# A change to a kernel

A Trainium2 kernel in raw Bass. Each change is traced through the code before it is run; then its result is given, and at the end why.

## The inputs

From the reference program:

~~~python
D_MODEL = 2048
BATCH = 1
SEQ = 256
DEPTH = 2
N_MEM = 256
EPS = 1e-6
SC_WIDTH = 1024
SC_KERNEL = 3
SSD_HEADS = 32
SSD_HEAD_DIM = 64
SSD_WIDTH = SSD_HEADS * SSD_HEAD_DIM
SSD_STATE = 128
SSD_GROUPS = 4
SSD_CONV = 4
SSD_CHUNK = 128
SSD_CONV_DIM = SSD_WIDTH + 2 * SSD_GROUPS * SSD_STATE
DT_MIN = 0.001
DT_MAX = 0.1
MLA_HEADS = 16
MLA_Q_RANK = 768
MLA_KV_RANK = 512
MLA_NOPE = 128
MLA_ROPE = 64
MLA_V = 128
MLA_WIDTH = MLA_HEADS * MLA_V
ROPE_THETA = 10000.0
Q_BLOCK = 128
MEM_HEADS = 4
MEM_HEAD_DIM = 128
MEM_WIDTH = MEM_HEADS * MEM_HEAD_DIM
EVEN_SPLITS = (SC_WIDTH, SC_WIDTH, SC_WIDTH, SC_WIDTH,
               SSD_WIDTH, SSD_CONV_DIM, SSD_HEADS, MEM_WIDTH, MEM_WIDTH)
EVEN_IN = sum(EVEN_SPLITS)
EVEN_OUT = SC_WIDTH + SSD_WIDTH + MEM_WIDTH
ODD_SPLITS = (MLA_Q_RANK, MLA_KV_RANK, MLA_ROPE, MLA_WIDTH, MEM_WIDTH, MEM_WIDTH)
ODD_IN = sum(ODD_SPLITS)
ODD_OUT = MLA_WIDTH + MEM_WIDTH
DEPTH_2 = 1
CHUNK = 64
N_MIXERS = 4
D_FF = 4 * D_MODEL
LRU_C = 8.0
def setup_inputs(seed=0):
    out = dict(first_inputs(seed))
    for name, value in second_inputs(seed + 1).items():
        if name != "x":
            out[name + "_2"] = value
    return out
def setup_inputs(seed=0):
    import zlib
    import numpy as np
    out = dict(_drawn_inputs(seed))
    spreads = {}
    factors = {'mem_norm_w': 8.0,
     'ssd_conv_b': 4.463,
     'norm1_w': 4.374,
     'mla_q_norm_w': 8.0,
     'mla_kv_norm_w': 6.811,
     'norm2_2': 3.304,
     'final_norm_2': 2.883,
     'ret_gn_gain_2': 5.112}
    for name, (base, spread) in spreads.items():
        noise = np.random.default_rng([zlib.crc32(name.encode()), seed]).standard_normal(out[name].shape)
        drawn = base * np.exp(spread * noise) if base else spread * noise
        out[name] = __import__('jax').numpy.asarray(drawn.astype(out[name].dtype))
    for name, factor in factors.items():
        out[name] = (out[name] * factor).astype(out[name].dtype)
    return out
~~~

## The kernel

This version passes the check below. Parts that the changes do not touch are left out, as marked.

~~~python
from contextlib import ExitStack
import numpy as np
import concourse.bass as bass
from concourse import mybir
P = 128
T = 256
D = 2048
EPS = 1e-6
AHEAD = 2
HALF = 8
F32 = mybir.dt.float32
F32R = mybir.dt.float32r
# ... lines 13 to 21 left out
LOG_EXP, EXP_TANH = "natural_log_exp_and_others", "exp_and_others"
# ... lines 23 to 42 left out
VEC = {}
# ... lines 44 to 48 left out
    VEC[_name] = (_at, _at + _n)
    _at += _n
NVEC = _at
CONST = {}
# ... lines 53 to 57 left out
class Count:
    def __init__(self, first, per=0, i=0):
        self.first, self.per, self.i = first, per, i
    def __call__(self, j, lead=0):
        return self.i * self.per + (self.first + j + lead)
    def slot(self, j, n):
        assert self.per % n == 0
        return (self.first + j) % n
    def half(self, j, h, lead=0):
        return self.i * (2 * self.per) + (2 * (self.first + j) + h + 1 + lead)
    def filled(self, j):
        assert self.per % 4 == 0
        return self.i * (self.per * 4) + 16 * ((self.first + j) // 4 + 1)
def build(nc, streams, w_dt, vecs, consts, mla_mask, ret_tab, ret_decay, pos, x, mem, out):
    ctx = ExitStack()
    with ctx:
# ... lines 74 to 77 left out
        NB = 2
# ... lines 79 to 81 left out
        hs = sb("hs", [P, 16, 2, T], F32R)
        ys = sb("ys", [P, 20, 2, T], F32R)
        lat = sb("lat", [P, 10, 2, T], F32R)
        xT = sb("xT", [P, 16, T])
        kv = sb("kv", [P, 2048])
# ... lines 87 to 89 left out
        vec = sb("vec", [P, NVEC])
        con = sb("con", [P, NCONST])
        GEN = 4610
        gen = sb("gen", [P, GEN])
        pj = ctx.enter_context(nc.psum_tensor("pj", [P, 2, 512], F32))
        mx = ctx.enter_context(nc.psum_tensor("mx", [P, 6, 512], F32))
# ... lines 96 to 98 left out
        ident, ones, upto, after = (con[:, CONST[n][0]:CONST[n][1]] for n in ("ident", "ones", "upto", "after"))
        keys = kv[:, 0:1024].rearrange("p (n t) -> p n t", n=4)
        values = kv[:, 1024:2048].rearrange("p (m c) -> p m c", m=2)
        xflat = xT[:].rearrange("p a b -> p (a b)")
        def V(name, k=0):
            a = VEC[name][0] + k
            return vec[:, a:a + 1]
        def carve(start, sizes):
            views, at = [], start
            for n in sizes:
                if at < GEN and at + n > GEN:
                    at = GEN
                views.append(gen[:, at:at + n] if at + n <= GEN else xflat[:, at - GEN:at - GEN + n])
                at += n
            assert at <= GEN + 16 * T, at
            return views
# ... lines 115 to 124 left out
        def outputs(name, i=0):
            return Count(first_out[name], outs_per.get(name, len(PHASES[name][0])) if PHASES[name][1] > 1 else 0, i)
# ... lines 127 to 154 left out
        evacuated = sem("evacuated")
        names = """mem_rows0 mem_rows1 mem_rows2 mem_rows3 x_rows con_loaded vec_loaded wdt_loaded mem_squares mem_var mem_rsqrt mem_diag mem_row
            x_squares x_var x_rsqrt x_diag x_row transposed part_hi part_taken x_turned x_copied x_normed x_hi h0_ready
            keys_ready kv_spilled kv_free kv_loaded gate_tanh
            y_gate dt_split dt_raw dt_copied dt_logits dt_exp_in dt_exp dt_ready dte_logits dte_ready x_tile x_square
            x_spilled x_loaded acc_ready stat_ready var_ready rsqrt_ready h_hi h_ready conv_begun
            conv_done conv_tanh bc_ready cb_ready cb_taken brow_ready seg_rhs seg_ready decay_ready
# ... lines 162 to 168 stand in the diff
            rows_turned rows_copied gain_saved gain_loaded fin_add fin_square fin_var fin_rsqrt fin_root fin_act fin_dve
            out_done""".split()
        S = {n: sem(n) for n in names}
        block = ctx.enter_context(nc.Block())
        total_panels = p0
        def run(engine, name, body, first=0):
            n = PHASES[name][1]
            last = n - 1 if name == ORDER[-1] or name.startswith("up") else n
            if last - first == 1:
                body(first)
            else:
                with engine.Fori(first, last) as i:
                    body(i)
            if last < n:
                body(last)
        NORM = {"ssd": 0, "b_latent": 4, "kv": 5, "q": 6, "b_final": 7, "b_ret": 8, "ret_a": 9, "ret_b": 13, "b_mlp": 17}
# ... lines 185 to 203 left out
        rstd = wdt[:].rearrange("p a b -> p (a b)")[:, 0:258]
# ... lines 205 to 219 left out
        state, eqx, mo_s, xdte = r0, r1, bT, gen[:, 1032:1544]
# ... lines 221 to 223 left out
        ssq = xflat[:, 3072:4096].rearrange("p (a t) -> p a t", a=4)
        cosT, sinT, krA, krB, latr = carve(0, [256, 256, 256, 256, 2560])
        lraw = latr.rearrange("p (a t) -> p a t", a=10)
# ... lines 227 to 237 stand in the diff
        rq, t12, q_r, k_r, vt_r, sd, dec, cs_r, th_r = carve(0, [512, 512, 512, 512, 512, 384, 384, 512, 512])
        o_r = kv[:, 0:1024].rearrange("p (a t) -> p a t", a=4)
        vrow_r = kv[:, 1024:2048].rearrange("p (k c) -> p k c", k=2)
        sg_r = gen[:, 1024:2048].rearrange("p (a t) -> p a t", a=4)
        sq_r = gen[:, 0:1024].rearrange("p (a t) -> p a t", a=4)
        v_sum, v_mean = small[:, 208:210], small[:, 216:218]
        up_t = [kv[:, 256 * k:256 * k + 256] for k in range(4)]
# ... lines 245 to 291 left out
        def _(pool):
            pool.nop().then_inc(S["kv_free"], 1)
            def spill(i):
                pool.wait_ge(evacuated, outputs("mem", i)(5, 1 + NB))
                pool.wait_ge(S["keys_ready"], i * 1 + 1)
                pool.dma_start(kv_spill[i], kv[:]).then_inc(S["kv_spilled"], 16)
# ... lines 298 to 305 left out
            pool.dma_start(x_spill, xflat).then_inc(S["x_spilled"], 16)
            pool.wait_ge(S["x_spilled"], 16)
            pool.wait_ge(S["ssd_gated"], 8)
            pool.dma_start(xflat[:, 0:2048], x_spill[:, 0:2048]).then_inc(S["x_loaded"], 16)
            pool.wait_ge(S["x_loaded"], 16)
            pool.wait_ge(S["y_ssd"], 16)
            pool.dma_start(xflat[:, 2048:], x_spill[:, 2048:]).then_inc(S["x_loaded"], 16)
            pool.wait_ge(S["y_mem"], 4)
            pool.dma_start(kv[:], kv_spill[0]).then_inc(S["kv_loaded"], 16)
            pool.dma_start(pos_i, pos).then_inc(S["pos_loaded"], 16)
# ... lines 316 to 323 stand in the diff
                pool.wait_ge(evacuated, outputs("mla", i)(2, 1 + NB))
                for h in range(4):
                    a, b = 32 * h, 32 * (h ^ 1)
                    ins = nc.gpsimd.tensor_tensor(qro[a:a + 32], qr[b:b + 32], sinT[b:b + 32], ALU.mult)
                ins.then_inc(S["rope_turned"], 1)
            run(pool, "mla", mla_body)
            pool.wait_ge(S["y_mla"], 8)
            pool.dma_start(xflat[:, 2048:], x_spill[:, 2048:]).then_inc(S["x_loaded"], 16)
# ... lines 332 to 345 left out
        def _(act):
            A = nc.scalar.activation
            def split(name, i, j, h):
                it = part(name, i, j, h)
                if it:
                    c, p, s, a, b = it
                    act.wait_ge(loaded[c.slot(p, 4)], c.filled(p))
                    if h == 0 or (name in ("out0", "out1") and j % 2 == 0) or (name, j) == ("mla", 6) or (by_rows(name, j) and j != 7):
                        act.wait_ge(half_started, c.half(p - 2, h, 1))
                    w, hi, lo = weights(name, i, j + AHEAD, c, p, s, h, a, b)
                    A(hi, w, ACT.Copy).then_inc(hi_ready, 1)
            def copy_half(name, i, o, weight=1):
                c = outputs(name, i)
                act.wait_ge(output_ready, c(o, 1))
                A(half[:, c.slot(o, NB)], pj[:, c.slot(o, NB), 0:T], ACT.Copy).then_inc(half_copied, weight)
            def rows_out(name, i, r, dst, scale=1.0, sums=None):
                O = outputs(name, i)
                act.wait_ge(output_ready, O(4 + r, 1))
                A(dst, pj[:, O.slot(4 + r, NB)], ACT.Copy, scale=scale, accum_out=sums).then_inc(half_copied, 1)
                act.drain().then_inc(evacuated, 1)
            def rsqrt(k, v, y, weight=1):
                nc.scalar.preload_act_table_set(LOG_EXP)
                act.wait_ge(S["var_ready"], k)
                A(y, v, ACT.Ln)
                act.drain()
                A(y, y, ACT.Exp, scale=-0.5).then_inc(S["rsqrt_ready"], weight)
            act.dma_start(con[:], consts).then_inc(S["con_loaded"], 16)
            act.dma_start(vec[:], vecs).then_inc(S["vec_loaded"], 16)
# ... lines 374 to 455 left out
            def residual(name, ppo):
                gains, column_gain = NEXT.get(name, ([], None))
                def body(i):
                    for j in range(len(PHASES[name][0])):
# ... lines 460 to 464 left out
                        if j % ppo == ppo - 1:
# ... lines 466 to 471 left out
                            if column_gain:
                                A(hs[:, i * 4 + o, 0], xT[:, i * 4 + o], ACT.Copy,
                                  scale=dyn(column_gain, i, o)).then_inc(S["h_hi"], 1)
# ... lines 475 to 485 left out
            def ssd_body(i):
                O = outputs("ssd", i)
                M = Count(0, 1, i)
                for j in range(12):
                    if 2 <= j <= 7:
                        w = VEC["ssd_conv"][0] + 5 * (j - 2)
                        act.wait_ge(evacuated, O(j - 1, 1 + NB))
                        A(th[j % 2], cp[j % 2][:, 0:256], ACT.Identity, scale=vec[:, bass.ds(i * 30 + w, 1)],
                          bias=vec[:, bass.ds(i * 30 + (w + 4), 1)]).then_inc(S["conv_begun"], 1)
                    if 2 <= j <= 5:
                        act.wait_ge(S["seg_ready"], i * 4 + (j - 1))
                        A(em[j - 2], mx[:, 1 + j % 2], ACT.Exp).then_inc(S["decay_ready"], 1)
# ... lines 498 to 500 left out
                    if j == 5:
                        act.wait_ge(S["mem_pt"], M(0, 1))
                        A(pt_s, mx[:, 4], ACT.Copy).then_inc(S["mem_pt_copied"], 1)
                    if j == 5:
                        act.wait_ge(S["cb_ready"], i * 1 + 1)
                        A(brow, mx[:, 0, 256:384], ACT.Copy).then_inc(S["brow_ready"], 1)
                    if j == 7:
                        act.wait_ge(S["eq_logits"], i * 1 + 1)
                        A(eqx, mx[:, 2], ACT.Exp).then_inc(S["eq_ready"], 1)
                    if j >= 8:
                        act.wait_ge(evacuated, O(j - 1, 1 + NB))
                        A(sz[:, j - 8], cp[j % 2][:, 3:259], ACT.Tanh, scale=0.5).then_inc(S["z_tanh"], 1)
                    if j == 10:
                        act.wait_ge(S["state_ready"], i * 1 + 1)
                        A(state, mx[:, 5], ACT.Copy).then_inc(S["state_copied"], 1)
                    if j == 11:
                        act.wait_ge(S["ssd_gated"], i * 2 + 1)
                        A(ssq[:, 0:3], xs[:, 0:3], ACT.Square).then_inc(S["ssd_squares"], 1)
                        act.wait_ge(S["ssd_gated"], i * 2 + 2)
                        A(ssq[:, 3], xs[:, 3], ACT.Square).then_inc(S["ssd_squares"], 1)
# ... lines 521 to 527 left out
                    if j == 11:
                        nc.scalar.preload_act_table_set(EXP_TANH)
                        act.wait_ge(evacuated, O(11, 1 + NB))
                        A(th0, cv0, ACT.Tanh, scale=0.5).then_inc(S["mz_tanh"], 1)
                    split("ssd", i, j, 1)
                for n in range(4):
                    act.wait_ge(S["ssd_y"], i * 4 + n + 1)
                    A(ys[:, i * 4 + 4 + n, 0], xs[:, n], ACT.Copy).then_inc(S["y_ssd_hi"], 1)
# ... lines 536 to 538 left out
            def latent_body(i):
                for j in range(4):
                    split("latent", i, j, 0)
                    if i == 0 and j == 0:
                        rsqrt(NORM["b_latent"] + 1, nv, ny)
                    copy_half("latent", i, j)
                    split("latent", i, j, 1)
            latent_body(0)
            latent_body(1)
            act.wait_ge(S["angle_ready"], 1)
            A(sinT, ang, ACT.Sin)
# ... lines 550 to 564 stand in the diff
                for j in range(4):
                    if j == 3:
                        mem_exp(M, 2, lambda u: mx[:, u], [p_m[:, 0:512], p_m[:, 512:1024]],
# ... lines 568 to 585 stand in the diff
                        act.wait_ge(S["mla_shift"], i * 1 + 1)
                        for u in range(2):
                            for q, a, b in ((0, 0, 128), (1, 128, 384)):
                                k = 2 * u + q
                                e = s_[:, 384 * u + a:384 * u + b]
                                A(e, e, ACT.Exp, scale=MLA_SCALE, bias=pstat[:, k:k + 1],
                                  accum_out=pstat[:, 4 + k:5 + k])
                        act.drain().then_inc(S["mla_probs"], 1)
# ... lines 594 to 599 stand in the diff
                        copy_half("mla", i, j)
                    if j == 4:
                        act.wait_ge(output_ready, O(5, 1))
                        A(vrow_, pj[:, O.slot(5, NB)], ACT.Copy).then_inc(half_copied, 1)
                        act.drain().then_inc(evacuated, 1)
                    if j == 5:
                        copy_half("mla", i, 6)
                    if j == 7:
                        act.wait_ge(S["mla_pt"], i * 1 + 1)
                        A(pt_.rearrange("p (u c) -> p u c", u=2), mx[:, 3:5, 0:384],
                          ACT.Copy).then_inc(S["mla_pt_copied"], 1)
                        copy_half("mla", i, 7)
# ... lines 612 to 618 stand in the diff
                    O = outputs(name, i)
                    for j in range(12):
                        if j == 9:
                            act.wait_ge(S["ret_pv"], i * 1 + (first + 1))
                            o_psum = mx[:, 3:5].rearrange("p b c -> p (b c)")
                            A(gen[:, 0:1024], o_psum, ACT.Square).then_inc(S["ret_squares"], 1)
                            A(kv[:, 0:1024], o_psum, ACT.Copy).then_inc(S["ret_o"], 1)
                        if j >= 9:
                            n = j - 9
                            act.wait_ge(evacuated, O(j - 3, 1 + NB))
                            A(th_r[:, T * (n % 2):T * (n % 2) + T], sg_r[:, n], ACT.Tanh,
                              scale=0.5).then_inc(S["ret_tanh"], 1)
# ... lines 631 to 633 left out
                        if j == 11:
                            act.wait_ge(S["ret_gated"], i * 1 + (first + 1))
                            A(ys[:, bass.ds(i * 4, 3)][:, :, 0], o_r[:, 0:3], ACT.Copy).then_inc(S["ret_hi"], 1)
# ... lines 637 to 644 left out
                    act.wait_ge(evacuated, O(9, 1 + NB))
                    A(th_r[:, T:2 * T], sg_r[:, 3], ACT.Tanh, scale=0.5).then_inc(S["ret_tanh"], 1)
# ... lines 647 to 654 left out
            for b in range(FF_BLOCKS):
                def up_body(i, opening=False):
                    for j in range(4):
# ... lines 658 to 662 left out
                        if b == 0 and j in (1, 2):
                            act.wait_ge(S["rows_turned"], i * 2 + j)
                            A(fin_part(i, j - 1), mx[:, 1 + j], ACT.Copy).then_inc(S["rows_copied"], 1)
                def down_body(i):
                    name = f"down{b}"
                    for j in range(4):
# ... lines 669 to 671 left out
                        if j == 3:
                            act.wait_ge(output_ready, outputs(name, i)(1, 1))
                            act.nop().then_inc(half_copied, 2)
                        split(name, i, j, 1)
                    if name == LAST:
                        for r in range(2):
# ... lines 678 to 680 left out
                            if isinstance(i, int):
# ... lines 682 to 686 left out
                                A(fin[:, 4 + r:5 + r], fin[:, 4 + r:5 + r], ACT.Exp,
                                  scale=-0.5).then_inc(S["fin_rsqrt"], 1)
# ... lines 689 to 700 left out
        def _(dve):
            v = nc.vector
            TT, TS, STT = v.tensor_tensor, v.tensor_scalar, v.scalar_tensor_tensor
            def split(name, i, j, h):
                it = part(name, i, j, h)
                if it:
                    c, p, s, a, b = it
                    dve.wait_ge(hi_ready, c.half(p, h))
                    w, hi, lo = weights(name, i, j + AHEAD, c, p, s, h, a, b)
                    TT(lo, w, hi.bitcast(F32), ALU.subtract).then_inc(split_ready, 1)
            def evac(name, i, o, dst, weight=1, scale=None, via=None):
                c = outputs(name, i)
                dve.wait_ge(half_copied, c(o, 1))
                k = c.slot(o, NB)
                if scale is None:
                    TT(dst, pj[:, k, T:2 * T], half[:, k], ALU.add).then_inc(evacuated, weight)
                else:
                    via = dst if via is None else via
                    TT(via, pj[:, k, T:2 * T], half[:, k], ALU.add)
                    dve.drain()
                    TT(dst, via, scale, ALU.mult).then_inc(evacuated, weight)
            def hi_lo(dst, src):
                dve.drain()
                v.tensor_copy(dst[0], src)
                dve.drain()
                return TT(dst[1], src, dst[0].bitcast(F32), ALU.subtract)
            def newton(vv, y, t, out_, s=1.0):
                TT(t, y, y, ALU.mult)
                dve.drain()
                TT(t, t, vv, ALU.mult)
                dve.drain()
                TS(t, t, -0.5, 1.5, ALU.mult, ALU.add)
                dve.drain()
                ins = TT(out_, y, t, ALU.mult)
                dve.drain()
                return ins
            def variance(k, bank, n, vv, a=0, b=T):
                dve.wait_ge(S["stat_ready"], k)
                TS(vv, mx[:, bank, a:b], 1.0 / n, EPS, ALU.mult, ALU.add).then_inc(S["var_ready"], 1)
# ... lines 740 to 887 left out
            def residual(name, ppo, opp=1, x_all=None):
# ... lines 889 to 893 left out
                def body(i):
                    def column(gain, o):
                        return vec[:, bass.ds(i * 4 + (VEC[gain][0] + o), 1)]
                    for j in range(len(PHASES[name][0])):
# ... lines 898 to 910 left out
                        if j % ppo == ppo - 1 and gains:
# ... lines 912 to 914 left out
                            if column_gain:
                                dve.wait_ge(S["h_hi"], i * 4 + (SQ[name] + o + 1))
                                STT(out=hs[:, i * 4 + o, 1], in0=xT[:, i * 4 + o], scalar=column(column_gain, o),
                                    in1=hs[:, i * 4 + o, 0].bitcast(F32), op0=ALU.mult,
                                    op1=ALU.subtract).then_inc(S["h_ready"], 1)
# ... lines 920 to 937 left out
            def softmax_shift(M, heads, scores):
                for u in range(heads):
                    dve.wait_ge(S["mem_scores"], M(u, 1))
                    v.reduce_max(mstat[:, 4 * u:4 * u + 2], scores(u).rearrange("p (q k) -> p q k", q=2), AX.X)
                    dve.drain()
                    TS(mstat[:, 4 * u:4 * u + 2], mstat[:, 4 * u:4 * u + 2], -MEM_SCALE, None,
                       ALU.mult).then_inc(S["mem_shift"], 1)
            def softmax_scale(M, heads, probs):
                for u in range(heads):
                    dve.wait_ge(S["mem_probs"], M(u, 1))
                    v.reciprocal(mstat[:, 4 * u + 2:4 * u + 4], mstat[:, 4 * u + 2:4 * u + 4])
                    dve.drain()
                    for q in range(2):
# ... lines 951 to 966 stand in the diff
            def ssd_body(i):
                w0 = VEC["ssd_conv"][0]
                M = Count(0, 1, i)
# ... lines 970 to 982 left out
                def silu(n):
                    dve.wait_ge(S["conv_tanh"], i * 6 + (n + 1))
                    dst = (bT, cT, xs[:, 0], xs[:, 1], xs[:, 2], xs[:, 3])[n]
# ... lines 986 to 1005 left out
                for j in range(12):
# ... lines 1007 to 1016 left out
                    if j == 5:
                        dve.wait_ge(S["seg_ready"], i * 4 + 3)
                        TT(r0.rearrange("p (h d) -> p h d", h=8),
                           da[:, 1, bass.ds(i * 8, 8)].unsqueeze(2).to_broadcast([P, 8, 64]),
                           ones[:, 0:64].unsqueeze(1).to_broadcast([P, 8, 64]), ALU.mult).then_inc(S["eq_lhs"], 1)
# ... lines 1022 to 1077 left out
                dve.wait_ge(S["rsqrt_ready"], i * 1 + 1)
# ... lines 1079 to 1083 left out
                hi_lo((ys[:, i, 0], ys[:, i, 1]), cv1).then_inc(S["y_mem"], 1)
# ... lines 1085 to 1089 left out
                for n in range(4):
                    dve.wait_ge(S["y_ssd_hi"], i * 4 + n + 1)
                    TT(ys[:, i * 4 + 4 + n, 1], xs[:, n], ys[:, i * 4 + 4 + n, 0].bitcast(F32),
                       ALU.subtract).then_inc(S["y_ssd"], 1)
# ... lines 1094 to 1097 left out
            def latent_body(i):
                for j in range(4):
                    split("latent", i, j, 0)
                    if i == 0 and j == 0:
                        inverse_rms(NORM["b_latent"] + 1, 0, D, nv, ny, nt, rstd[:, 0:T])
                    evac("latent", i, j, lraw[:, i * 4 + j], scale=rstd[:, 0:T], via=(krA, krB)[j % 2])
# ... lines 1104 to 1109 stand in the diff
            TS(ang, tt_, V("inv_freq"), None, ALU.mult)
            dve.drain()
            TS(kk_, ang, float(np.float32(1 / (2 * np.pi))), 12582912.0, ALU.mult, ALU.add)
            dve.drain()
# ... lines 1114 to 1123 left out
            TS(ang, ang, pi, -pi, ALU.min, ALU.max).then_inc(S["angle_ready"], 1)
            dve.wait_ge(S["sin_ready"], 1)
            TT(cosT, cosT, cosT, ALU.mult)
            TS(sinT, sinT, V("sin_sign"), None, ALU.mult)
            dve.drain()
            TS(cosT, cosT, -2.0, 1.0, ALU.mult, ALU.add)
            dve.drain()
# ... lines 1131 to 1172 stand in the diff
                dve.wait_ge(S["mem_pv"], M(1, 1))
                STT(out=mt_m.rearrange("p (u t) -> p u t", u=2), in0=mx[:, 4:6, 0:256], scalar=0.5,
                    in1=mz_m.rearrange("p (u t) -> p u t", u=2), op0=ALU.mult, op1=ALU.mult)
# ... lines 1176 to 1183 stand in the diff
                dve.wait_ge(S["mla_tanh"], i * 1)
                STT(out=zz_, in0=zt_, scalar=1.0, in1=zz_, op0=ALU.add, op1=ALU.mult)
                dve.drain()
                dve.wait_ge(S["mla_pv"], i * 1)
                STT(out=zt_, in0=mx[:, 5], scalar=0.5, in1=zz_, op0=ALU.mult, op1=ALU.mult)
                yy = ys[:, bass.ds(i * 2 + 2, 2)]
                hi_lo((yy[:, :, 0], yy[:, :, 1]), zt_.rearrange("p (u t) -> p u t", u=2)).then_inc(S["y_mla"], 1)
            def mla_body(i, opening=False):
                for j in range(8):
                    if j == 5:
                        if not opening:
                            mla_gate(i)
                        dve.wait_ge(S["mla_scores"], i * 1 + 1)
                        TT(s3, mx[:, 0:2, 0:384], mask.unsqueeze(1).to_broadcast([P, 2, 384]), ALU.add)
                        dve.drain()
                        pm = pstat[:, 0:4].rearrange("p (u q) -> p u q", u=2)
                        v.reduce_max(pm[:, :, 0], s3[:, :, 0:128], AX.X)
                        v.reduce_max(pm[:, :, 1], s3[:, :, 128:384], AX.X)
                        dve.drain()
                        TS(pstat[:, 0:4], pstat[:, 0:4], -MLA_SCALE, None, ALU.mult).then_inc(S["mla_shift"], 1)
                    if j == 6:
                        dve.wait_ge(S["mla_probs"], i * 1 + 1)
                        v.reciprocal(pstat[:, 8:12], pstat[:, 4:8])
                        dve.drain()
                        for u in range(2):
                            for q, a, b in ((0, 0, 128), (1, 128, 384)):
                                k = 8 + 2 * u + q
# ... lines 1211 to 1216 stand in the diff
                    if j == 3:
                        evac("mla", i, 4, kn[1])
                        dve.wait_ge(S["rope_turned"], i * 1 + 1)
                        TT(qr, qr, cosT, ALU.mult)
                        dve.drain()
                        TT(qr, qr, qro, ALU.add)
                        dve.drain().then_inc(S["qk_ready"], 1)
                    elif j < 3:
                        evac("mla", i, j, (qn[0], qn[1], qr)[j])
                    elif j in (5, 7):
                        g = (j - 5) // 2
                        evac("mla", i, 6 + g, zz_[:, T * g:T * g + T], scale=rstd[:, 0:T])
                    split("mla", i, j, 1)
# ... lines 1230 to 1234 left out
            def ret_variance():
                dve.wait_ge(S["stat_ready"], NORM["b_ret"] + 1)
# ... lines 1237 to 1241 left out
                dve.drain().then_inc(S["var_ready"], 2)
            def ret_inverse():
                dve.wait_ge(S["rsqrt_ready"], NORM["b_ret"] + 1)
# ... lines 1245 to 1256 left out
            def ret_body(name, first):
                def body(i, opening=False):
# ... lines 1259 to 1284 left out
                    for j in range(12):
# ... lines 1286 to 1327 left out
                        if j == 11:
                            dve.wait_ge(S["ret_hi"], i * 1 + (first + 1))
                            yy = ys[:, bass.ds(i * 4, 3)]
# ... lines 1331 to 1338 left out
                    yy = ys[:, i * 4 + 3]
# ... lines 1340 to 1346 left out
            for b in range(FF_BLOCKS):
                def up_body(i, opening=False):
                    for j in range(4):
# ... lines 1350 to 1363 left out
                        yy = ys[:, i * 4 + j]
# ... lines 1365 to 1425 left out
        def _(pe):
# ... lines 1427 to 1483 left out
            def whole(name, i, j, src, before={}, mid={}, o=None):
                panel(name, i, j, [(j if o is None else o, tiles(src, 0, 16), 0, True, True, 1)], before, mid)
# ... lines 1486 to 1622 left out
            def mem_scores(q_, key_, bank):
                for q in range(2):
                    ins = mm(mx[:, bank, T * q:T * q + T], q_[:, 128 * q:128 * q + 128], key_, start=True, stop=True)
                ins.then_inc(S["mem_scores"], 1)
            def mem_pt(probs, bank):
# ... lines 1628 to 1637 left out
            def ssd_body(i):
                O = outputs("ssd", i)
                M = Count(0, 1, i)
# ... lines 1641 to 1653 left out
                def scores():
                    pe.wait_ge(evacuated, O(0, 1 + NB))
                    mem_scores(mq_s, keys[:, i], 3)
# ... lines 1657 to 1662 left out
                def stat():
                    pe.wait_ge(S["ssd_summed"], i * 1 + 1)
                    mm(mx[:, 5, 0:T], ones, ssq[:, 0], start=True, stop=True).then_inc(S["stat_ready"], 1)
                for j in range(12):
# ... lines 1667 to 1671 left out
                    if j == 5:
                        pe.wait_ge(S["mem_pt_copied"], M(0, 1))
                        mem_pv(vh_s, pt_s, 3)
                    if j == 4:
# ... lines 1676 to 1680 left out
                        pe.wait_ge(S["mem_scaled_probs"], M(0, 1))
# ... lines 1682 to 1705 left out
            def latent_body(i):
                for j in range(4):
                    if i == 0 and j == 0:
                        whole("latent", i, j, hs, {15: (S["h_ready"], 16)}, {14: lambda: square_sum(1)})
                    else:
                        whole("latent", i, j, hs)
# ... lines 1712 to 1741 stand in the diff
                    mm(mx[:, 5, T * u:T * u + T], vrow_[:, 128 * u:128 * u + 128], pt_[:, 384 * u:384 * u + 256],
                       start=True, stop=False)
                    ins = mm(mx[:, 5, T * u + 128:T * u + 256], vrow_[:, T + 128 * u:T + 128 * u + 128],
                             pt_[:, 384 * u + 256:384 * u + 384], start=False, stop=True)
                ins.then_inc(S["mla_pv"], 1)
            def mla_body(i, opening=False):
                O = outputs("mla", i)
                kv_t, q_t, h_t = tiles(lat, 0, 4), tiles(lat, 4, 10), tiles(hs, 0, 16)
                def scores():
                    pe.wait_ge(S["qk_ready"], i * 1 + 1)
                    for u, kr_ in enumerate((krA, krB)):
                        for q, a, n in ((0, 0, 128), (1, 128, 256)):
                            dst = mx[:, u, a:a + n]
                            mm(dst, qn[u][:, 128 * q:128 * q + 128], kn[u][:, 0:n], start=True, stop=False)
                            ins = mm(dst, qr[:, 128 * q:128 * q + 128], kr_[:, 0:n], start=False, stop=True)
                    ins.then_inc(S["mla_scores"], 1)
# ... lines 1758 to 1763 left out
                def values_panel():
# ... lines 1765 to 1767 left out
                    pe.wait_ge(evacuated, O(5, 1))
                    for r in range(2):
                        for t in range(4):
                            dst = bank[:, T * r:T * r + T]
# ... lines 1772 to 1778 left out
                for j in range(8):
                    if j == 4:
                        values_panel()
                        continue
                    panel("mla", i, j, (
                        [(0, q_t, 0, True, True, 1)], [(1, q_t, 0, True, True, 1)], [(2, q_t, 0, True, True, 1)],
# ... lines 1785 to 1792 stand in the diff
            mla_values(8)
            pe.wait_ge(S["y_mla"], 7)
            residual("out1", 2, ys, {18: (S["y_mla"], 8)})
            def ret_body(name, first):
                def body(i, opening=False):
                    def stat():
                        pe.wait_ge(S["ret_summed"], i * 1 + (first + 1))
                        mm(mx[:, 5, 0:T], ones, sq_r[:, 0], start=True, stop=True).then_inc(S["stat_ready"], 1)
                    def pv():
                        pe.wait_ge(S["ret_vcent"], i * 1 + (first + 1))
                        pe.wait_ge(S["decay_used"], i * 1 + (first + 1))
                        for n in range(4):
                            dst = mx[:, 3 + n // 2, T * (n % 2):T * (n % 2) + T]
# ... lines 1806 to 1834 left out
            def up_panel(name, i, j):
# ... lines 1836 to 1838 left out
                pe.wait_ge(evacuated, O(j, 1))
# ... lines 1840 to 1964 left out
def _constants():
# ... lines 1966 to 1970 left out
    mask = np.concatenate([causal, np.zeros((P, 128), np.float32), causal], axis=1)
# ... lines 1972 to 1977 left out
    seen = tk // 64 <= tq // 64
# ... lines 1979 to 1983 left out
def kernel(**inputs):
# ... lines 1985 to 1987 left out
    con, mask, tab, decay = _constants()
# ... lines 1989 to 2002 left out
~~~

## The check

Each version is built for the chip and then run in the instruction-level simulator with its race detector on. The run must end, and the outputs must be finite and agree with the reference within bounds. A version can fail by a data race, a semaphore race, a deadlock, NaN or inf, wrong values, a read of memory that it has not written, or a refusal by the build. The simulator fills memory that was never written with NaN and refuses most reads of bytes that still belong to an earlier tile.

## Change 1, to the kernel above

~~~diff
--- before.py
+++ after.py
@@ -162,7 +162,8 @@
             mix_ready ydiag_ready xs_ready xs_rows xdt_ready state_ready state_copied yoff_ready
             eq_lhs eq_logits eq_ready z_tanh mz_tanh ssd_gated ssd_squares ssd_summed ssd_y y_ssd_hi y_ssd mem_scores
             mem_shift mem_probs mem_scaled_probs mem_pt mem_pt_copied mem_pv y_mem pos_loaded
-            angle_ready sin_ready mask_loaded latent_ready latent_squares lat_ready krope_ready
+            angle_ready sin_ready mask_loaded latent_ready latent_squares latent_sums lat_root lat_scaled lat_hi lat_ready
+            krope_in krope_ready
             rope_turned qk_ready mla_scores mla_shift mla_probs mla_probs_scaled
             mla_pt mla_pt_copied mla_pv mla_tanh y_mla ret_tab_loaded decay_loaded decay_used ret_qk
             ret_scores ret_pv ret_o ret_vcent ret_squares ret_summed ret_gated ret_hi ret_tanh y_ret y_up
@@ -227,11 +228,12 @@
         lnv, lny, lnt, lrstd = carve(3584, [256] * 4)
         mq_m, mz_m, mt_m, vh_m, p_m, pt_m = carve(GEN, [512, 512, 512, 512, 1024, 1024])
         lsq = xflat[:, 0:2560].rearrange("p (a t) -> p a t", a=10)
-        norm_q = lnv, lny, lnt, lrstd
-        norm_kv = [xflat[:, 2560 + 256 * k:2816 + 256 * k] for k in range(4)]
+        norm_lat = gen[:, 3584:4096], gen[:, 4096:4608], xflat[:, 2560:3072], xflat[:, 3072:3584]
+        LATENTS = {(0, 1): 4, (0, 2): 6, (1, 0): 8, (1, 1): 0, (1, 2): 2}
         rope_t = xflat[:, 3584:3840]
         qn_, kn_, vt_, vrow_, zz_, zt_, qr, qro = carve(1024, [512] * 6 + [256] + [256])
-        mask, s_, pt_ = carve(GEN + 2048, [384, 768, 768])
+        s_, pt_ = carve(GEN + 2432, [768, 768])
+        mask = kv[:, 0:384]
         qn, kn, vtm = ([w[:, 0:256], w[:, 256:512]] for w in (qn_, kn_, vt_))
         ang, kk_, tt_ = lnv, lny, lnt
         pos_i = lrstd.bitcast(I32)
@@ -316,8 +318,29 @@
             pool.wait_ge(S["h_ready"], 16)
             pool.dma_start(x_spill, xflat).then_inc(S["x_spilled"], 16)
             pool.wait_ge(S["x_spilled"], 32)
+            pool.wait_ge(S["krope_in"], 1)
+            for h in range(4):
+                a, b = 32 * h, 32 * (h ^ 1)
+                nc.gpsimd.tensor_tensor(rope_t[a:a + 32], krA[b:b + 32], sinT[b:b + 32], ALU.mult)
+            pool.drain()
+            nc.gpsimd.tensor_tensor(krA, krA, cosT, ALU.mult)
+            pool.drain()
+            nc.gpsimd.tensor_tensor(krA, krA, rope_t, ALU.add)
+            pool.drain()
+            nc.gpsimd.tensor_copy(krB[64:128], krA[64:128])
+            nc.gpsimd.memset(krB[0:64], 0.0)
+            pool.drain()
+            nc.gpsimd.memset(krA[64:128], 0.0).then_inc(S["krope_ready"], 1)
+            pool.drain()
+            pool.wait_ge(S["lat_root"], 1)
+            for c in LATENTS.values():
+                for u in range(2):
+                    a = 256 * (c + u >= 4)
+                    nc.gpsimd.tensor_tensor(lraw[:, c + u], lraw[:, c + u], norm_lat[3][:, a:a + 256],
+                                            ALU.mult).then_inc(S["lat_scaled"], 1)
+            pool.wait_ge(S["mem_probs"], 8)
+            pool.dma_start(mask, mla_mask).then_inc(S["mask_loaded"], 16)
             pool.wait_ge(S["y_mem"], 8)
-            pool.dma_start(mask, mla_mask).then_inc(S["mask_loaded"], 16)
             pool.dma_start(xflat[:, 0:2048], x_spill[:, 0:2048]).then_inc(S["x_loaded"], 16)
             pool.wait_ge(S["x_loaded"], 48)
             def mla_body(i):
@@ -550,15 +573,26 @@
             A(cosT, ang, ACT.Sin, scale=0.5)
             act.drain().then_inc(S["sin_ready"], 1)
             for j in range(3):
-                if j == 2:
+                if j == 1:
                     act.wait_ge(S["x_spilled"], 32)
                     act.wait_ge(S["latent_ready"], 1)
-                    A(lsq, lraw, ACT.Square).then_inc(S["latent_squares"], 1)
+                    A(lsq[:, 0:8], lraw[:, 0:8], ACT.Square).then_inc(S["latent_squares"], 1)
+                if j == 2:
+                    act.wait_ge(S["latent_ready"], 2)
+                    A(lsq[:, 8:10], lraw[:, 8:10], ACT.Square).then_inc(S["latent_squares"], 1)
                 split("latent_tail", 0, j, 0)
                 copy_half("latent_tail", 0, j)
                 split("latent_tail", 0, j, 1)
-            rsqrt(NORM["kv"] + 1, *norm_kv[0:2])
-            rsqrt(NORM["q"] + 1, *norm_q[0:2])
+            nc.scalar.preload_act_table_set(LOG_EXP)
+            act.wait_ge(S["var_ready"], NORM["q"] + 1)
+            A(norm_lat[1], norm_lat[0], ACT.Ln)
+            act.drain()
+            A(norm_lat[1], norm_lat[1], ACT.Exp, scale=-0.5).then_inc(S["rsqrt_ready"], 2)
+            def mem_turned(i):
+                M = Count(4, 2, i)
+                for u in range(2):
+                    act.wait_ge(S["mem_pt"], M(u, 1))
+                    A(pt_m[:, 512 * u:512 * u + 512], mx[:, 2 + u], ACT.Copy).then_inc(S["mem_pt_copied"], 1)
             def memq_body(i):
                 O = outputs("memq", i)
                 M = Count(4, 2, i)
@@ -568,18 +602,23 @@
                                 [vh_m[:, 0:256], vh_m[:, 256:512]],
                                 lambda u: values[:, :, bass.ds(i * 256 + 128 * u, 128)])
                     split("memq", i, j, 0)
+                    if i and j == 0:
+                        act.wait_ge(S["lat_scaled"], 10)
+                        mem_turned(i - 1)
                     copy_half("memq", i, j)
-                    if j < 3:
-                        split("memq", i, j, 1)
+                    split("memq", i, j, 1)
+                    if (i, j) in LATENTS:
+                        k, c = list(LATENTS).index((i, j)), LATENTS[i, j]
+                        act.wait_ge(S["lat_scaled"], 2 * k + 2)
+                        for u in range(2):
+                            A(lat[:, c + u, 0], lraw[:, c + u], ACT.Copy, scale=V("kv_norm", c + u)
+                              ).then_inc(S["lat_hi"], 1)
                 act.wait_ge(evacuated, O(3, 1 + NB))
                 A(mt_m, mz_m, ACT.Tanh, scale=0.5).then_inc(S["mz_tanh"], 1)
-                for u in range(2):
-                    act.wait_ge(S["mem_pt"], M(u, 1))
-                    A(pt_m[:, 512 * u:512 * u + 512], mx[:, 2 + u], ACT.Copy).then_inc(S["mem_pt_copied"], 1)
-                split("memq", i, 3, 1)
             act.wait_ge(S["kv_loaded"], 16)
-            run(act, "memq", memq_body)
-            def mla_body(i):
+            memq_body(0)
+            memq_body(1)
+            def mla_body(i, opening=False):
                 O = outputs("mla", i)
                 for j in range(8):
                     if j == 6:
@@ -594,6 +633,8 @@
                     if j == 3:
                         copy_half("mla", i, 3)
                     split("mla", i, j, 0)
+                    if opening and j == 0:
+                        mem_turned(1)
                     if j == 3:
                         copy_half("mla", i, 4)
                     if j < 3:
@@ -612,7 +653,8 @@
                     split("mla", i, j, 1)
                 act.wait_ge(evacuated, O(7, 1 + NB))
                 A(zt_, zz_, ACT.Tanh, scale=0.5).then_inc(S["mla_tanh"], 1)
-            run(act, "mla", mla_body)
+            mla_body(0, True)
+            run(act, "mla", mla_body, 1)
             residual("out1", 2)
             def ret_body(name, first):
                 def body(i, opening=False):
@@ -951,16 +993,6 @@
                         ins = TS(probs[u][:, T * q:T * q + T], probs[u][:, T * q:T * q + T],
                                  mstat[:, 4 * u + 2 + q:4 * u + 3 + q], None, ALU.mult)
                     ins.then_inc(S["mem_scaled_probs"], 1)
-            def rope(dst, tmp):
-                for h in range(4):
-                    a, b = 32 * h, 32 * (h ^ 1)
-                    TT(tmp[a:a + 32], dst[b:b + 32], sinT[b:b + 32], ALU.mult)
-                dve.drain()
-                TT(dst, dst, cosT, ALU.mult)
-                dve.drain()
-                ins = TT(dst, dst, tmp, ALU.add)
-                dve.drain()
-                return ins
             dve.drain()
             v.memset(cp0[:, 0:3], 0.0)
             v.memset(cp1[:, 0:3], 0.0)
@@ -1104,6 +1136,7 @@
                     split("latent", i, j, 1)
             latent_body(0)
             latent_body(1)
+            dve.drain().then_inc(S["latent_ready"], 1)
             dve.wait_ge(S["pos_loaded"], 16)
             v.tensor_copy(tt_, pos_i)
             dve.drain()
@@ -1131,42 +1164,25 @@
             for j in range(3):
                 if j == 2:
                     dve.drain().then_inc(S["latent_ready"], 1)
+                    dve.wait_ge(S["latent_squares"], 1)
+                    TT(lsq[:, 0:2], lsq[:, 0:2], lsq[:, 2:4], ALU.add)
+                    TT(lsq[:, 4:6], lsq[:, 4:6], lsq[:, 6:8], ALU.add)
+                    dve.drain()
+                    TT(lsq[:, 0], lsq[:, 0], lsq[:, 1], ALU.add)
+                    dve.wait_ge(S["latent_squares"], 2)
+                    TT(lsq[:, 4:6], lsq[:, 4:6], lsq[:, 8:10], ALU.add)
+                    dve.drain()
+                    TT(lsq[:, 4], lsq[:, 4], lsq[:, 5], ALU.add)
+                    dve.drain().then_inc(S["latent_sums"], 1)
                 split("latent_tail", 0, j, 0)
                 evac("latent_tail", 0, j, lraw[:, 8 + j] if j < 2 else krA, scale=rstd[:, 0:T])
+                if j == 2:
+                    dve.drain().then_inc(S["krope_in"], 1)
                 split("latent_tail", 0, j, 1)
-            variance(NORM["kv"] + 1, 0, 512, norm_kv[0])
-            variance(NORM["q"] + 1, 1, 768, norm_q[0])
-            dve.drain()
-            rope(krA, rope_t)
-            v.tensor_copy(krB[64:128], krA[64:128])
-            v.memset(krB[0:64], 0.0)
-            dve.drain()
-            v.memset(krA[64:128], 0.0).then_inc(S["krope_ready"], 1)
-            dve.wait_ge(S["rsqrt_ready"], NORM["kv"] + 1)
-            newton(*norm_kv)
-            for c in range(4):
-                STT(out=lraw[:, c], in0=lraw[:, c], scalar=V("kv_norm", c), in1=norm_kv[3], op0=ALU.mult,
-                    op1=ALU.mult)
-            hi_lo((lat[:, 0:4, 0], lat[:, 0:4, 1]), lraw[:, 0:4]).then_inc(S["lat_ready"], 1)
-            dve.wait_ge(S["rsqrt_ready"], NORM["q"] + 1)
-            newton(*norm_q)
-            def normalise_q(c):
-                STT(out=lraw[:, c], in0=lraw[:, c], scalar=vec[:, bass.ds(c + VEC["kv_norm"][0], 1)],
-                    in1=lrstd, op0=ALU.mult, op1=ALU.mult)
-                yy = lat[:, c]
-                hi_lo((yy[:, 0], yy[:, 1]), lraw[:, c]).then_inc(S["lat_ready"], 1)
-            def memq_body(i):
+            variance(NORM["kv"] + 1, 0, 512, norm_lat[0][:, 0:256])
+            variance(NORM["q"] + 1, 1, 768, norm_lat[0][:, 256:512])
+            def mem_gate(i):
                 M = Count(4, 2, i)
-                for j in range(4):
-                    if j < 3:
-                        normalise_q(i * 3 + (4 + j))
-                    if j == 3:
-                        softmax_shift(M, 2, lambda u: mx[:, u])
-                        softmax_scale(M, 2, [p_m[:, 0:512], p_m[:, 512:1024]])
-                    split("memq", i, j, 0)
-                    evac("memq", i, j, (mq_m, mz_m)[j // 2][:, T * (j % 2):T * (j % 2) + T], scale=rstd[:, 0:T])
-                    if j < 3:
-                        split("memq", i, j, 1)
                 dve.wait_ge(S["mz_tanh"], i * 1 + 5)
                 STT(out=mz_m, in0=mt_m, scalar=1.0, in1=mz_m, op0=ALU.add, op1=ALU.mult)
                 dve.drain()
@@ -1176,8 +1192,30 @@
                 yy = ys[:, bass.ds(i * 2, 2)]
                 hi_lo((yy[:, :, 0], yy[:, :, 1]), mt_m.rearrange("p (u t) -> p u t", u=2)
                       ).then_inc(S["y_mem"], 2)
-                split("memq", i, 3, 1)
-            run(dve, "memq", memq_body)
+            def memq_body(i):
+                M = Count(4, 2, i)
+                for j in range(4):
+                    if i and j == 2:
+                        mem_gate(i - 1)
+                    if j == 3:
+                        softmax_shift(M, 2, lambda u: mx[:, u])
+                    split("memq", i, j, 0)
+                    if j == 3:
+                        softmax_scale(M, 2, [p_m[:, 0:512], p_m[:, 512:1024]])
+                    evac("memq", i, j, (mq_m, mz_m)[j // 2][:, T * (j % 2):T * (j % 2) + T], scale=rstd[:, 0:T])
+                    split("memq", i, j, 1)
+                    if (i, j) == (0, 0):
+                        dve.wait_ge(S["rsqrt_ready"], NORM["q"] + 1)
+                        newton(*norm_lat).then_inc(S["lat_root"], 1)
+                    if (i, j) in LATENTS:
+                        k, c = list(LATENTS).index((i, j)), LATENTS[i, j]
+                        for u in range(2):
+                            dve.wait_ge(S["lat_hi"], 2 * k + u + 1)
+                            STT(out=lat[:, c + u, 1], in0=lraw[:, c + u], scalar=V("kv_norm", c + u),
+                                in1=lat[:, c + u, 0].bitcast(F32), op0=ALU.mult, op1=ALU.subtract
+                                ).then_inc(S["lat_ready"], 1)
+            memq_body(0)
+            memq_body(1)
             dve.wait_ge(S["mask_loaded"], 16)
             s3 = s_.rearrange("p (u c) -> p u c", u=2)
             def mla_gate(i):
@@ -1211,6 +1249,8 @@
                                 e = s_[:, 384 * u + a:384 * u + b]
                                 ins = TS(e, e, pstat[:, k:k + 1], None, ALU.mult)
                         ins.then_inc(S["mla_probs_scaled"], 1)
+                    if opening and j == 3:
+                        mem_gate(1)
                     if j == 3:
                         evac("mla", i, 3, kn[0])
                     split("mla", i, j, 0)
@@ -1712,30 +1752,35 @@
             pe.wait_ge(S["h_ready"], 15)
             latent_body(0)
             latent_body(1)
+            def latent_sums():
+                pe.wait_ge(S["latent_sums"], 1)
+                for k in range(2):
+                    mm(mx[:, k, 0:T], ones, lsq[:, 4 * k], start=True, stop=True).then_inc(S["stat_ready"], 1)
             for j in range(3):
-                whole("latent_tail", 0, j, hs)
-            pe.wait_ge(S["latent_squares"], 1)
-            for k, (a, b) in enumerate(((0, 4), (4, 10))):
-                for c in range(a, b):
-                    ins = mm(mx[:, k, 0:T], ones, lsq[:, c], start=c == a, stop=c == b - 1)
-                ins.then_inc(S["stat_ready"], 1)
-            def memq_body(i):
-                O = outputs("memq", i)
+                whole("latent_tail", 0, j, hs, mid={12: latent_sums} if j == 2 else {})
+            def turn_probs(i):
                 M = Count(4, 2, i)
-                for j in range(4):
-                    whole("memq", i, j, hs)
-                    if j == 2:
-                        pe.wait_ge(evacuated, O(1, 1 + NB))
-                        for u in range(2):
-                            mem_scores(mq_m[:, T * u:T * u + T], keys[:, i * 2 + u], u)
                 for u in range(2):
                     pe.wait_ge(S["mem_scaled_probs"], M(u, 1))
                     mem_pt(p_m[:, 512 * u:512 * u + 512], 2 + u)
+            def mem_values(i):
+                M = Count(4, 2, i)
                 for u in range(2):
                     pe.wait_ge(S["mem_pt_copied"], M(u, 1))
                     mem_pv(vh_m[:, T * u:T * u + T], pt_m[:, 512 * u:512 * u + 512], 4 + u)
+            def memq_body(i):
+                O = outputs("memq", i)
+                def scores():
+                    pe.wait_ge(evacuated, O(1, 1 + NB))
+                    for u in range(2):
+                        mem_scores(mq_m[:, T * u:T * u + T], keys[:, i * 2 + u], u)
+                whole("memq", i, 0, hs, mid={8: lambda: turn_probs(i - 1)} if i else {})
+                whole("memq", i, 1, hs, mid={8: lambda: mem_values(i - 1)} if i else {})
+                whole("memq", i, 2, hs, mid={12: scores})
+                whole("memq", i, 3, hs)
             pe.wait_ge(S["kv_loaded"], 16)
-            run(pe, "memq", memq_body)
+            memq_body(0)
+            memq_body(1)
             def mla_values(i):
                 pe.wait_ge(S["mla_pt_copied"], i * 1)
                 for u in range(2):
@@ -1785,8 +1830,9 @@
                         [(3, kv_t, 0, True, True, 1), (4, kv_t, 4, True, True, 1)], None, [(6, h_t, 0, True, True, 1)],
                         [(7, h_t[0:8], 0, True, False, 1)], [(7, h_t[8:16], 0, False, True, 1)])[j],
                           mid={2: scores} if j == 5 else {4: turned} if j == 7 else {4: lambda: mla_values(i)}
-                          if j == 0 and not opening else {})
-            pe.wait_ge(S["lat_ready"], 7)
+                          if j == 0 and not opening else {3: lambda: turn_probs(1)} if j == 0 else
+                          {3: lambda: mem_values(1)} if j == 2 and opening else {})
+            pe.wait_ge(S["lat_ready"], 10)
             pe.wait_ge(S["krope_ready"], 1)
             mla_body(0, True)
             run(pe, "mla", mla_body, 1)
~~~

### Trace

1. Hunks in order.
   - Semaphores: adds `latent_sums lat_root lat_scaled lat_hi krope_in`.
   - Views: `norm_lat` covers gen 3584:4608 and xflat 2560:3584. `mask` moves to kv 0:384. `s_`, `pt_` are carved at xflat 2432.
   - Pool: takes the rope of krA/krB and ten scalings of `lraw`. The mask DMA now follows `mem_probs` 8.
   - ACT: squares come in two parts, there is one joint rsqrt, `mem_turned` is deferred, and ACT writes the `lat` hi halves.
   - DVE: loses `rope`, sums the squares, defers `mem_gate`, and writes the `lat` lo halves.
   - PE: two stat matmuls in latent_tail panel 2. `turn_probs` and `mem_values` move one iteration later. The wait becomes `lat_ready` 10.
   - memq is unrolled on all three engines.

2. Space of the views. GEN is 4610. The xflat views are mq_m 0:512, mz_m 512:1024, mt_m 1024:1536, vh_m 1536:2048, p_m 2048:3072, pt_m 3072:4096. The old mask took 2048:2432, so `s_` stays at 2432:3200 and `pt_` at 3200:3968. No memory is added.

3. Squares. DVE's first `latent_ready` increment follows `latent_body(1)`, so `lraw[:, 0:8]` is complete. The second follows evacs 8 and 9 and a drain. ACT waits for 1 and then 2, with `x_spilled` 32 before its first write to xflat. DVE at j=2 increments `latent_ready` before it waits for `latent_squares`, so there is no cycle.

4. Are the sums complete? kv: chunks 0,1 += 2,3, then 0 += 1, giving four chunks. q: 4,5 += 6,7, a drain, += 8,9, a drain, 4 += 5, giving six. Each dependent pair has a drain between, and `latent_sums` rides on a drain. PE reads `lsq[:, 0]` and `lsq[:, 4]` and writes banks 0 and 1, and `stat_ready` reaches 7 as before. The open panel accumulates in pj, so the `start=True` clears touch other banks.

5. Rsqrt. The two `variance` calls write halves 0:256 and 256:512, and `var_ready` reaches 7. ACT waits for `NORM["q"] + 1` = 7 and adds 2 to `rsqrt_ready`, which goes from 5 to 7. norm_lat[0] lies on ang/kk_, whose Sin reads ended before `sin_ready`. norm_lat[1] lies on tt_/pos_i, read earlier by DVE. `newton` returns its last TT, so `lat_root` is attached to the producer.

6. Rope on Pool. `krope_in` comes from a drain after the evac into krA, so cosT and sinT are done too. Do the cores see each other's output? The 32-partition shifts read krA written by DVE. `pool.drain()` stands before `krA *= cosT`, again before the add, before the copy, and before the memset of krA[64:128]. The Trainium skill's GPSIMD page warns that successive Pool instructions are no barrier between cores. Here the drains, and matching partitions in the later operations, cover that hazard. Inputs both start at b, all in SBUF: legal.

7. Scaling. LATENTS values are 4,6,8,0,2. `a` is 256 (the q half) for chunks 4..9 and 0 for 0..3. ACT waits for `2 * k + 2`: 2,4,6,8,10. `lat_hi` counts 1..10, and DVE waits for `2 * k + u + 1`. The order of k matches on all three. Is `V("kv_norm", 9)` the q gain? The removed `normalise_q` used c + kv_norm start for c up to 9, so yes. Squares read `lraw` before Pool overwrites it, through latent_sums, stat, rsqrt and lat_root.

8. Does pt_m overwrite the live norm_lat[3] (3072:3584) or rope_t (3584:3840)? The first pt_m write is `mem_turned(0)` in memq(1) j=0, after `lat_scaled` 10. Pool's rope precedes that. p_m overlaps the newton temporary at 2560:3072; its first write in memq(0) j=3 needs `mem_shift`, issued by DVE after newton.

9. memq(0) by hand. DVE evac 0 writes xflat 0:256, formerly lsq[0], but DVE has already waited for `stat_ready`. DVE (0,1) waits for `lat_hi` 1. ACT supplies it after its j=1 splits, on `lat_scaled` 2, from Pool on `lat_root`, raised at (0,0). PE panel 2 at tile 12 waits for evac 1, which is earlier on DVE. At j=3 DVE shifts, then splits h0; ACT exponentiates, then splits h0. No circular wait.

10. memq(1). PE j=0 mid 8 waits for `mem_scaled_probs` 5,6, produced in memq(0) j=3. ACT copies banks 2,3 before `copy_half` 0. PE j=1 mid 8 writes banks 4,5, and DVE runs `mem_gate(0)` before evac 2 rewrites mz_m. mt_m is rewritten only after evac 3. vh_m and p_m are rewritten at ACT j=3, after output 2, hence after PE's `mem_values(0)`. Scores into banks 0,1 follow PE's wait for the scaled probabilities.

11. mla(0). PE j=0 mid 3 turns the probabilities. ACT copies before `copy_half` 0. PE j=2 mid 3 makes the values, and DVE j=3 gates. `y_mem` is 4+2+2 = 8. Pool then loads xflat 0:2048 and only afterwards does the rope. DVE's `rope_turned` wait comes after `mem_gate(1)` in the same j=3, so no deadlock. `s_` is written at j=5, after `mem_pv` 8 shows pt_m read. `turned` writes banks 3,4 after DVE's read.

12. Mask in kv. Does the DMA strike live keys? `mem_probs` is 4 after ssd and 8 after memq(1). Keys 0,1 (kv 0:512) were read in memq(0); heads 2,3 start at 512 and values at 1024. DVE's last mask read is in the last mla body; the shown writers of kv come later, in ret. Hidden DMA lines for the ret tables could matter but cannot be judged.

13. lraw against qn_/vrow_: PE waits for `lat_ready` 10 before mla, so every reader of lraw is done before the mla evacs. krB's last use as `via` precedes `krope_in`.

14. Unrolling: Count works with integer i, as latent_body(0) and (1) do. In memq, `copy_half` still precedes split h1, so a half buffer is free. The bodies of `part` and `panel` are left out.

15. Nothing found fails. The riskiest new access is the pt_m write over norm_lat[3], closed by `act.wait_ge(S["lat_scaled"], 10)`. Second is the mask over the keys, closed by `pool.wait_ge(S["mem_probs"], 8)`. The forecast is a pass.

Verdict before the run: it passes the check (chance of passing: 82 in 100).

### Result

The version passed the check.

## Why change 1 passed

A near version failed with a data race:

~~~text
RaceCondition: Serialization hazard (Pool instruction with Q7 core 0 writing SBUF partitions 64-79 then Pool instruction with Q7 core 4 writing SBUF partitions 64-79): the earlier instruction is Pool instruction #23 and engine Pool is only synchronized with Pool instructions through #22 when the current instruction issues; two Q7 cores both reading, or both writing, the same 16 SBUF partitions at the same time can corrupt data and hang the Pool engine (seen on trn2 hardware). Make the Pool engine wait for the earlier instruction's completion before it issues the current one.
Earlier instruction:
[cut]
~~~

From that version to this one:

~~~diff
--- before.py
+++ after.py
@@ -332,4 +332,5 @@
             pool.drain()
             nc.gpsimd.memset(krA[64:128], 0.0).then_inc(S["krope_ready"], 1)
+            pool.drain()
             pool.wait_ge(S["lat_root"], 1)
             for c in LATENTS.values():
~~~

The easiest place to break is the move of the rope onto Pool. Q7 cores are counted from the operand's start partition. In `nc.gpsimd.memset(krA[64:128], 0.0)` core 0 therefore writes partitions 64 to 79. The next Pool compute is the first `lraw` scaling, whose output starts at partition 0, so core 4 writes 64 to 79. The bytes differ, but the message's rule forbids two cores writing the same 16 partitions at once.

The added `pool.drain()` after the memset separates them. The near version lacks exactly that line. Its message names core 0 then core 4 on 64-79, with Pool synchronized only through #22 while the earlier instruction is #23; #23 is likely this memset and the later one the first scaling. `pool.wait_ge(S["lat_root"], 1)` does not help, because DVE raises `lat_root` in newton without waiting for `krope_ready`.

The changes of start from the 32-partition pieces to the full-width multiply, from the full-width add to `krB[64:128]`, and from `krB[0:64]` to `krA[64:128]` each have their own drain. The four pieces among themselves, and `krB[64:128]` followed by `krB[0:64]`, have none, but they write disjoint partitions and read disjoint partitions. The buffer reuses hold through `act.wait_ge(S["lat_scaled"], 10)` before pt_m overwrites norm_lat[3], and `pool.wait_ge(S["mem_probs"], 8)` before the mask lands on keys 0 and 1.

On a chip. No chip run of this version is shown, and a pass in the simulator leaves that open.

The trace in hindsight. The forecast was right. Steps 8 and 12 closed the buffer reuses, but the risk shown by the near run was not closed by its reason.

Step 6 is false in "matching partitions in the later operations, cover that hazard". The memset at start 64 gives partitions 64-79 to core 0, and the scaling at start 0 gives them to core 4. Step 6 also listed four of the five drains in the block and left out the deciding one, after the krA memset. It looked for stale reads, not for two cores writing the same partitions.

Step 12 left hidden DMA lines open and step 14 the bodies of `part` and `panel`; the pass settles both for the simulator only.

To carry over. When work moves to Pool, map each operand's partitions to Q7 cores from its start partition, and where consecutive instructions start at different partitions, look for a Pool drain or completion wait between them even if they touch different buffers.
